# A change to a kernel

A Trainium2 kernel in raw Bass. Each change is traced through the code before it is run; then its result is given, and at the end why.

## The inputs

From the reference program:

~~~python
D_MODEL = 1024
BATCH = 1
SEQ = 1024
DEPTH = 1
DEC_BATCH = 1
DEC_SEQ = 64
PAST_LEN = 512
CHUNK = 64
D_CONV = 1024
CONV_W = 3
N_HEADS = 16
N_KV_HEADS = 4
HEAD_DIM = 64
GQA_GROUP = N_HEADS // N_KV_HEADS
WINDOW = 128
WINDOW_CHUNKS = WINDOW // CHUNK
ROPE_THETA = 10000.0
ATTN_SCALE = HEAD_DIM ** -0.5
N_EXPERTS = 64
TOP_K = 8
N_EXPERT_GROUPS = 8
TOPK_GROUPS = 4
D_EXPERT = 256
D_SHARED = 256
ROUTED_SCALE = 2.5
DISPATCH_BLOCK = 128
EPS = 1e-6
Q_DIM = N_HEADS * HEAD_DIM
KV_DIM = N_KV_HEADS * HEAD_DIM
SPLITS = (D_CONV, D_CONV, D_CONV, Q_DIM, KV_DIM, KV_DIM, D_MODEL, D_MODEL)
D_IN = sum(SPLITS)
kernel_name = 'hybrid_stream_conv_swa_moe_step'
_drawn_inputs = setup_inputs
def setup_inputs(seed: int = 0) -> dict:
    key = jax.random.key(seed)
    ks = jax.random.split(key, 24)
    def nrm(k, shape, s):
        return jax.random.normal(k, shape, jnp.float32) * s
    L = DEPTH
    return {
        'x_prompt': nrm(ks[0], (BATCH, SEQ, D_MODEL), 1.0),
        'x_sample': nrm(ks[1], (DEC_BATCH, DEC_SEQ, D_MODEL), 1.0),
        'cache_k': nrm(ks[2], (L, DEC_BATCH, WINDOW, N_KV_HEADS, HEAD_DIM), 1.0),
        'cache_v': nrm(ks[3], (L, DEC_BATCH, WINDOW, N_KV_HEADS, HEAD_DIM), 1.0),
        'state_conv': nrm(ks[4], (L, DEC_BATCH, CONV_W - 1, D_CONV), 1.0),
        'c_prompt': nrm(ks[5], (BATCH, D_MODEL), 1.0),
        'c_sample': nrm(ks[6], (DEC_BATCH, D_MODEL), 1.0),
        'w_ada': nrm(ks[7], (L, D_MODEL, 6 * D_MODEL), 0.5 * D_MODEL ** -0.5),
        'b_ada': nrm(ks[8], (L, 6 * D_MODEL), 0.02),
        'w_in': nrm(ks[9], (L, D_MODEL, D_IN), D_MODEL ** -0.5),
        'w_conv': nrm(ks[10], (L, CONV_W, D_CONV), CONV_W ** -0.5),
        'w_conv_out': nrm(ks[11], (L, D_CONV, D_MODEL), D_CONV ** -0.5),
        'w_attn_o': nrm(ks[12], (L, Q_DIM, D_MODEL), Q_DIM ** -0.5),
        'attn_sinks': nrm(ks[13], (L, N_HEADS), 0.5),
        'w_mix_out': nrm(ks[14], (L, D_MODEL, D_MODEL), D_MODEL ** -0.5),
        'w_router': nrm(ks[15], (L, D_MODEL, N_EXPERTS), D_MODEL ** -0.5),
        'router_bias': nrm(ks[16], (L, N_EXPERTS), 0.01),
        'w_exp_gate': nrm(ks[17], (L, N_EXPERTS, D_MODEL, D_EXPERT), D_MODEL ** -0.5),
        'w_exp_up': nrm(ks[18], (L, N_EXPERTS, D_MODEL, D_EXPERT), D_MODEL ** -0.5),
        'w_exp_down': nrm(ks[19], (L, N_EXPERTS, D_EXPERT, D_MODEL), D_EXPERT ** -0.5),
        'w_sh_gate': nrm(ks[20], (L, D_MODEL, D_SHARED), D_MODEL ** -0.5),
        'w_sh_up': nrm(ks[21], (L, D_MODEL, D_SHARED), D_MODEL ** -0.5),
        'w_sh_down': nrm(ks[22], (L, D_SHARED, D_MODEL), D_SHARED ** -0.5),
        'final_gain': 1.0 + nrm(ks[23], (D_MODEL,), 0.02),
    }
def setup_inputs(seed=0):
    import zlib
    import numpy as np
    out = dict(_drawn_inputs(seed))
    spreads = {}
    factors = {'attn_sinks': 8.0, 'final_gain': 2.904}
    for name, (base, spread) in spreads.items():
        noise = np.random.default_rng([zlib.crc32(name.encode()), seed]).standard_normal(out[name].shape)
        drawn = base * np.exp(spread * noise) if base else spread * noise
        out[name] = __import__('jax').numpy.asarray(drawn.astype(out[name].dtype))
    for name, factor in factors.items():
        out[name] = (out[name] * factor).astype(out[name].dtype)
    return out
~~~

## The kernel

This version passes the check below. Parts that the changes do not touch are left out, as marked.

~~~python
import numpy as np
import concourse.bass as bass
from concourse import mybir
from contextlib import ExitStack
F32 = mybir.dt.float32
F32R = mybir.dt.float32r
BF16 = mybir.dt.bfloat16
I32 = mybir.dt.int32
ALU = mybir.AluOpType
ACT = mybir.ActivationFunctionType
AX = mybir.AxisListType
P = 128
D = 1024
KT = D // P
SEQ = 1024
DEC = 64
TOK = SEQ + DEC
NT = -(-TOK // P)
PAST = 512
CHUNK = 64
WINDOW = 128
NQ, NKV, HD = 16, 4, 64
HALF = HD // 2
SCALE = HD ** -0.5
NE, TOPK, NG, GS, TOPG = 64, 8, 8, 8, 4
DE = 256
DSH = 256
ROUTED_SCALE = 2.5
EPS = 1e-6
# ... lines 30 to 32 left out
NCH, CH = 4, TOK // 4
# ... lines 34 to 36 left out
NCOL = NBP
# ... lines 38 to 40 left out
SH1, SC1, G1, SH2, SC2, G2 = range(6)
# ... lines 42 to 53 left out
def constants():
# ... lines 55 to 68 left out
    pos = np.concatenate([np.arange(SEQ), PAST + np.arange(NT * P - SEQ)]).astype(np.float32)
    freq = (10000.0 ** (-np.arange(HALF) / HALF)).astype(np.float32)
    ang = (pos[:, None] * freq[None, :]).astype(np.float32).astype(np.float64)
# ... lines 72 to 77 stand in the diff
    def __call__(self, ins):
        self.n += 1
        ins.then_inc(self.sem, 1)
        self.eng.wait_ge(self.sem, self.n)
def rows_of(t):
    return P if t < NT - 1 else TOK - (NT - 1) * P
class Program:
    def __init__(self, nc, I, O):
        self.nc, self.I, self.O = nc, I, O
# ... lines 87 to 89 left out
    def link_of(self, eng, name):
        if name not in self.links:
            self.links[name] = Link(eng, self.kept_sem(f"chain_{name}"))
        self.links[name].eng = eng
        return self.links[name]
# ... lines 95 to 98 left out
    def kept_sem(self, name):
        return self.top.enter_context(self.nc.semaphore(name))
    def clear_old(self, sp):
        for s in self.ended:
            sp.sem_clear(s)
    def end_stage(self):
        for s in self.ended:
            self.nc.release_semaphore(s)
        self.ended, self.of_stage = self.of_stage, []
    def sb(self, name, shape, dt=F32):
        cm = self.nc.sbuf_tensor(name, shape, dt)
        t = cm.__enter__()
        self.live[name] = cm
        return t
    def alias(self, name, shape, dt):
        cm = self.nc.sbuf_tensor(name, shape, dt)
        t = cm.__enter__()
        cm.__exit__(None, None, None)
        return t
# ... lines 118 to 122 left out
    def free(self, *names):
        for n in names:
            self.live.pop(n).__exit__(None, None, None)
    def build(self):
        nc = self.nc
        self.live = {}
        with self.top:
# ... lines 130 to 132 left out
            self.mod_rows = nc.dram_tensor("mod_rows", (96, P), F32, kind="Internal").ap()
            self.h2_rows = nc.dram_tensor("h2_rows", (TOK, D + NE), F32, kind="Internal").ap()
            self.x2_rows = nc.dram_tensor("x2_rows", (TOK, D), F32, kind="Internal").ap()
            self.sum_rows = nc.dram_tensor("sum_rows", (TOK, D), F32, kind="Internal").ap()
# ... lines 137 to 143 left out
            self.ord_e = self.sb("ord_e", [1, NE], I32)
# ... lines 145 to 152 left out
            early_late = self.sb("early_late", [P, NT * D])
            self.mix_room = early_late[:, SHARED:NT * D]
            self.wqkv = early_late[:, 0:2 * KT * 512].rearrange("p (b k n) -> p b k n", b=2, k=KT)
# ... lines 156 to 165 stand in the diff
            self.kT = self.sb("kT", [P, NKV, SEQ + WINDOW + DEC])
            self.V2 = self.sb("V2", [P, 19, KVD])
# ... lines 168 to 181 left out
            self.end_stage()
            self.free("mT", "w_ahead", "fourth", "third", "hT", "early_late")
            self.sb("shared_again", [P, SHARED])
# ... lines 185 to 192 stand in the diff
        nc, I = self.nc, self.I
        S = self.sem
# ... lines 195 to 199 left out
        sq, ms, rt, xn_ready, xt, ev_a, ev_v = map(S, ("n1_sq", "n1_ms", "n1_root", "n1_xn", "n1_xt", "n1_ev_act", "n1_ev_dve"))
        w_loaded = [S(f"wq_loaded{i}") for i in range(2)]
# ... lines 202 to 205 left out
        hT, mod = self.hT, self.modcol
# ... lines 207 to 209 left out
        with ExitStack() as st:
# ... lines 211 to 220 left out
            ss, m, r, ri = (sb(f"n1_{n}", [P, NT]) for n in ("ss", "m", "r", "ri"))
# ... lines 222 to 235 left out
            with nc.Block() as block:
# ... lines 237 to 282 left out
                def _(pool):
                    for t in range(NT):
                        R = rows_of(t)
                        if t >= 3:
                            pool.wait_ge(xn_ready, t - 2)
                        pool.dma_start(x[:R, t % 3, :], self.x_rows(t)).then_inc(x_loaded[t % 3], 16)
# ... lines 289 to 309 left out
                    def transposes(u):
                        cb, t = units[u]
                        R = rows_of(t)
                        pe.wait_ge(roped, u + 1)
                        if u >= 2:
                            pe.wait_ge(q_ev, u - 1)
                        for j in range(4):
                            last = pe.transpose(pt[u % 2][:, j, 0:R], rot[:R, u % 2, j * P:(j + 1) * P], self.ident[:R, :R])
                        last.then_inc(q_t, 1)
# ... lines 319 to 443 left out
                def _(act):
# ... lines 445 to 511 left out
                    act.copy(kT[:, :, SEQ:SEQ + WINDOW], pt[NU % 2][:, :, :]).then_inc(q_ev, 1)
# ... lines 513 to 518 stand in the diff
        h_hi_done, h_lo_done = S("h_hi"), S("h_lo")
        self.branch_w = {"at": self.kept_sem("mg_at_w"), "cv": self.kept_sem("mg_cv_w")}
        hT, hs = self.hT, (self.h_hi, self.h_lo)
# ... lines 522 to 531 left out
        with ExitStack() as st:
            sb = lambda n, s, d=F32: st.enter_context(nc.sbuf_tensor(n, s, d))
            ps = lambda n, s, d=F32: st.enter_context(nc.psum_tensor(n, s, d))
# ... lines 535 to 540 stand in the diff
            es = sb("at_es", [P, 2, 4])
# ... lines 542 to 551 left out
            with nc.Block() as block:
                @block.sync
                def _(sp):
# ... lines 555 to 563 stand in the diff
                def _(pe):
# ... lines 565 to 602 left out
                    scores(1)
# ... lines 604 to 612 stand in the diff
                    link = self.link_of(dve, "dve")
# ... lines 614 to 688 left out
    def conv_branch(self):
        nc, I, O = self.nc, self.I, self.O
        S = self.sem
        LEN = SEQ + DEC + 4
        w_in = I["w_in"][0]
        w_loaded = [self.conv_w, S("cv_w1"), S("cv_w2")]
        small, job, c_read, x_read, b_read, st_t, st_ev, tail_ready, tail_t, tail_ev = map(
            S, ("cv_small", "cv_job", "cv_c_read", "cv_x_read", "cv_b_read", "cv_state_t", "cv_state_ev",
                "cv_tail_ready", "cv_tail_t", "cv_tail_ev"))
# ... lines 698 to 701 left out
        with ExitStack() as st:
# ... lines 703 to 715 left out
            COLS = (C_C, C_X, C_B)
# ... lines 717 to 728 left out
                    def load(i, jj):
                        at = COLS[jj % 3] + jj // 3 * P
                        cols = slice(at, at + P) if isinstance(i, int) and i == 0 else bass.ds(i * 256 + at, P)
                        sp.dma_start(w[jj % 3][:, :, :], w_in[:, cols].rearrange("(k p) n -> p k n", p=P)).then_inc(w_loaded[jj % 3], 16)
# ... lines 733 to 814 left out
                        def link(ins):
                            count[0] += 1
                            ins.then_inc(own, 1)
                            dve.wait_ge(own, i * PER + count[0])
# ... lines 819 to 854 left out
    def branch(self, name, gate_at, out_name, x32, x_hi, x_lo):
        nc, I = self.nc, self.I
        S = self.sem
        first = name == "at"
# ... lines 859 to 861 left out
        if first:
            self.conv_w = self.kept_sem("cv_w0")
        else:
            v = self.hT[:, :, :].rearrange("p k n -> p (k n)")
            self.mix_bc = v[:, 0:6 * D].rearrange("p (g v n) -> p g v n", g=2, v=3)
            self.mix_x = v[:, 6 * D:8 * D].rearrange("p (t n) -> p t n", t=2)
            self.mix_bc_loaded, self.mix_w_loaded = self.kept_sem("mx_bc"), self.kept_sem("mx_w")
            self.mix_x_loaded = [self.kept_sem(f"mx_x{i}") for i in range(2)]
        flat = self.mod_rows.rearrange("r p -> (r p)")
# ... lines 871 to 873 left out
        with ExitStack() as st:
            sb = lambda n, s, d=F32: st.enter_context(nc.sbuf_tensor(n, s, d))
            ps = lambda n, s, d=F32: st.enter_context(nc.psum_tensor(n, s, d))
            wp = [[sb(f"mg_{name}_{o}_{n}", [P, KT, P], F32R) for n in ("hi", "lo")] for o in ("gate", "out")]
            t = sb(f"mg_{name}_t", [P, NCH, CH])
            ph = [ps(f"mg_{name}_ph{i}", [P, 4, 512]) for i in range(2)]
            with nc.Block() as block:
                @block.sync
                def _(sp):
                    self.clear_old(sp)
                    def load(o, i):
                        src, at = ((I["w_in"][0], gate_at), (I[out_name][0], 0))[o]
                        cols = bass.ds(i * P + at, P) if not isinstance(i, int) else slice(i * P + at, i * P + at + P)
                        sp.dma_start(w[:, :, :], src[:, cols].rearrange("(k p) n -> p k n", p=P)).then_inc(loaded, 16)
# ... lines 888 to 971 left out
    def mix_and_route(self):
        nc, I = self.nc, self.I
        S = self.sem
        w_loaded, bc_loaded, x_loaded = self.mix_w_loaded, self.mix_bc_loaded, self.mix_x_loaded
        wr_loaded, mixed, x2_done, sq, ms, rt, h2_ready, t_done, t_ev, lg, sig = map(
# ... lines 977 to 979 left out
        bias_l, chosen, mask_ready, ranked, counted, size_ready, size_rows, order_ready, order_rows, nblk_ready, less_ready, start_done, \
# ... lines 981 to 986 stand in the diff
        hp, hc = self.hot[:, :, 0:P], self.hot[:, :, P:P + NCOL]
        RING = 16
        a_, wdn = self.sh_a, self.sh_wd
        NF = DSH // P
        units = [(c, f) for c in range(NCH) for f in range(NF)]
        EACH = NT * TOPK // (len(units) - 2)
        with ExitStack() as st:
            sb = lambda n, s, d=F32: st.enter_context(nc.sbuf_tensor(n, s, d))
            ps = lambda n, s, d=F32: st.enter_context(nc.psum_tensor(n, s, d))
# ... lines 996 to 1019 left out
            ss, m, r, ri = (sb(f"mx_{n}", [P, NT]) for n in ("ss", "m", "r", "ri"))
# ... lines 1021 to 1069 left out
            with nc.Block() as block:
                @block.sync
                def _(sp):
# ... lines 1073 to 1098 left out
                    for t in range(NT - 3, NT):
                        weights(t)
# ... lines 1101 to 1106 stand in the diff
                        R = rows_of(t)
                        if t >= 2:
# ... lines 1109 to 1225 left out
                def _(dve):
# ... lines 1227 to 1325 left out
                    dve.tensor_copy(lof[:, :], lo[:, :])
                    link(dve.tensor_copy(hif[:, :], hi[:, :]))
# ... lines 1328 to 1334 stand in the diff
                    dve.tensor_tensor(inb[:, :], cmpb[:, :], cmpe[:, :], ALU.subtract).then_inc(cmp_ready, 1)
                    dve.tensor_single_scalar(self.n_pairs[:, :], nbi[:, :], 1, ALU.logical_shift_right)
# ... lines 1337 to 1359 left out
                    link(dve.tensor_scalar(miss[:, :], tabf[:, :], 0.0, NOWHERE, ALU.is_equal, ALU.mult))
                    link(dve.scalar_tensor_tensor(tabf[:, :], tabf[:, :], -1.0, miss[:, :], ALU.add, ALU.add))
# ... lines 1362 to 1371 stand in the diff
        transposed = S("ex_transposed")
        x_hi, x_lo = S("ex_x_hi"), S("ex_x_lo")
        gu_hi, gu_lo, dn_hi, dn_lo = S("ex_gu_hi"), S("ex_gu_lo"), S("ex_dn_hi"), S("ex_dn_lo")
# ... lines 1375 to 1377 left out
        h_hi, h_lo = S("ex_h_hi"), S("ex_h_lo")
# ... lines 1379 to 1408 stand in the diff
            h_f = s_[:, :].rearrange("p (c f) -> p f c", f=NF)
# ... lines 1410 to 1425 left out
            with nc.Block() as block:
                @block.sync
                def _(sp):
                    self.clear_old(sp)
                    def expert(w):
                        return table(sp, self.ord_e, w, NE - 1)
                    def load(p, e, slot):
                        src = srcs[p][bass.ds(e, 1)].rearrange("e (p k) n -> p (e k n)", p=P)
                        if p < 2:
                            dst = stage_gu[:, bass.ds(slot, 1), p * PIECE:(p + 1) * PIECE].rearrange("p s n -> p (s n)")
                        else:
                            dst = stage_dn[:, bass.ds(slot, 1), :].rearrange("p s n -> p (s n)")
                        sp.dma_start(dst, src).then_inc(w_loaded[p], 16)
# ... lines 1439 to 1448 stand in the diff
                        e = expert(i + 2)
                        wait(gu_lo, i * 4 + 4)
                        for p in range(2):
                            wait(w_loaded[p], i * 16 + 32)
                            load(p, e, i % 2)
# ... lines 1454 to 1459 stand in the diff
                    def wait(sem, value):
                        pool.wait_ge(sem, value)
                        pool.sem_inc(turn, 1)
                    def gather(o):
                        pool.indirect_dma_start(xr[o][:, :], None, self.h2_rows, bass.IndirectOffsetOnAxis(ap=ixx[o][:, 0:1], axis=0),
                                                bounds_check=TOK - 1, oob_is_err=False).then_inc(rows_gathered[o], 16)
                    def scatter(o, landed_before, value):
                        wait(y_stored[1 - o], landed_before)
                        wait(y_ready, value)
                        pool.indirect_dma_start(self.sum_rows, bass.IndirectOffsetOnAxis(ap=ixy[o][:, 0:1], axis=0),
                                                y[o][:, :, :].rearrange("p a n -> p (a n)"), None,
                                                bounds_check=TOK - 1, oob_is_err=False,
                                                compute_op=ALU.add).then_inc(y_stored[o], 16)
                    def weight(o, b):
                        e = table(pool, self.blk_e, b, NE - 1)
                        pool.tensor_copy(place_w[:, bass.ds(b, 1)], xr[o][:, bass.ds(e + D, 1)]).then_inc(weights, 1)
# ... lines 1476 to 1488 stand in the diff
                        weight(o, o)
                        pool.wait_ge(idx, 4 + o)
# ... lines 1491 to 1498 stand in the diff
                    pool.wait_ge(idx, 6)
# ... lines 1500 to 1512 left out
                    wait(idx, m * 4 + 3)
                    scatter(1, m * 16 + 16, m * 4 + 6)
                    wait(rows_gathered[0], m * 16 + 16)
# ... lines 1516 to 1521 stand in the diff
                    def rows(o, landed, lo_value):
                        pe.wait_ge(rows_gathered[o], landed)
# ... lines 1524 to 1545 left out
                    def downs(b, ordinal):
                        slot = ordinal % 2
                        pe.wait_ge(h_lo, b + 3)
                        for j in range(2):
                            pe.wait_ge(dn_lo, ordinal * 2 + (j + 1))
                            pe.wait_ge(y_ready, b * 2 + (j + 5))
                            for f in range(NF):
                                for a, c in PASSES:
                                    w = wdn[c][:, bass.ds(slot, 1), f * D + j * 512:f * D + (j + 1) * 512].rearrange("p s n -> p (s n)")
# ... lines 1555 to 1574 stand in the diff
                    hiddens(0)
# ... lines 1576 to 1585 left out
                    with pe.Fori(0, m - 1) as q:
                        for o in range(2):
# ... lines 1588 to 1593 stand in the diff
                    def split_gu(ordinal, slot):
                        act.wait_ge(w_loaded[0], ordinal * 16 + 16)
                        act.wait_ge(w_loaded[1], ordinal * 16 + 16)
                        for q in range(NQ4):
                            act.copy(gu_piece(0, slot, q), gu_raw(slot, q)).then_inc(gu_hi, 1)
                    def split_dn(ordinal, slot):
                        act.wait_ge(w_loaded[2], ordinal * 16 + 16)
                        for j in range(2):
                            act.copy(dn_piece(0, slot, j), dn_raw(slot, j)).then_inc(dn_hi, 1)
                    def columns(b):
                        for r in range(2):
                            act.wait_ge(transposed, b * 2 + (r + 1))
                            act.copy(xT[0][:, 4 * r:4 * r + 4, :], pt[r][:, :, :]).then_inc(x_hi, 1)
                    def y_out(o, b, landed):
                        act.wait_ge(y_stored[o], landed)
                        for j in range(2):
                            act.wait_ge(down, b * 2 + (j + 5))
                            act.copy(y[o][:, j, :], py[j][:, :]).then_inc(y_ready, 1)
                    def sigmoid(b):
                        act.wait_ge(gate_up, b + 1)
                        act.activation(s_[:, :], pgu[:, 0:DE], ACT.Sigmoid).then_inc(sig_done, 1)
# ... lines 1615 to 1645 stand in the diff
                            columns(b + 2)
# ... lines 1647 to 1655 left out
                    with act.Fori(0, m - 1) as q:
                        for o in range(2):
# ... lines 1658 to 1663 stand in the diff
                    def split_gu(ordinal, slot):
                        for q in range(NQ4):
                            dve.wait_ge(gu_hi, ordinal * 4 + (q + 1))
                            dve.tensor_tensor(gu_piece(1, slot, q), gu_raw(slot, q), gu_piece(0, slot, q).bitcast(F32),
                                              ALU.subtract).then_inc(gu_lo, 1)
                    def split_dn(ordinal, slot):
                        for j in range(2):
                            dve.wait_ge(dn_hi, ordinal * 2 + (j + 1))
                            dve.tensor_tensor(dn_piece(1, slot, j), dn_raw(slot, j), dn_piece(0, slot, j).bitcast(F32),
                                              ALU.subtract).then_inc(dn_lo, 1)
                    def columns(b):
                        for r in range(2):
                            dve.wait_ge(x_hi, b * 2 + (r + 1))
                            dve.tensor_tensor(xT[1][:, 4 * r:4 * r + 4, :], pt[r][:, :, :], xT[0][:, 4 * r:4 * r + 4, :].bitcast(F32),
                                              ALU.subtract).then_inc(x_lo, 1)
                    def silu(b):
# ... lines 1680 to 1684 left out
                        dve.tensor_tensor(s_[:, :], s_[:, :], pgu[:, DE:2 * DE], ALU.mult).then_inc(hidden, 1)
                    def hiddens(b):
                        dve.wait_ge(h_hi, b + 1)
                        dve.tensor_tensor(hT[1][:, :, :], ph[:, :, :], hT[0][:, :, :].bitcast(F32), ALU.subtract).then_inc(h_lo, 1)
# ... lines 1689 to 1704 stand in the diff
                            columns(b + 2)
# ... lines 1706 to 1709 left out
                        if not last:
                            following = table(dve, self.blk_split, b + 1, NE - 1)
                            with dve.If(following >= 1):
                                split_dn(following, following % 2)
                    with dve.Fori(0, m - 1) as q:
# ... lines 1715 to 1803 stand in the diff
def kernel(**inputs):
# ... lines 1805 to 1819 left out
~~~

## The check

Each version is built for the chip and then run in the instruction-level simulator with its race detector on. The run must end, and the outputs must be finite and agree with the reference within bounds. A version can fail by a data race, a semaphore race, a deadlock, NaN or inf, wrong values, a read of memory that it has not written, or a refusal by the build. The simulator fills memory that was never written with NaN and refuses most reads of bytes that still belong to an earlier tile.

## Change 1, to the kernel above

~~~diff
--- before.py
+++ after.py
@@ -72,6 +72,8 @@
     for at, f in ((C_COS, np.cos), (C_SIN, np.sin)):
         c[:, at:at + NT * HALF] = f(ang).reshape(NT, P, HALF).transpose(1, 0, 2).reshape(P, -1)
     return c
+PIECE = KT * DE
+GU_AT = 3 * D
 class Link:
     def __init__(self, eng, sem):
         self.eng, self.sem, self.n = eng, sem, 0
@@ -156,10 +158,14 @@
             self.oT = early_late[:, 0:KT * TOK].rearrange("p (k n) -> p k n", k=KT)
             self.mix_room = early_late[:, SHARED:NT * D]
             self.cv_room = early_late[:, :]
+            self.stage_dn = self.alias("ex_stage_dn", [P, 2, PIECE], F32)
             self.h_lo, self.hT = self.both("hT", [P, KT, TOK])
             self.oT_hi, self.cT = self.both("third", [P, KT, TOK])
             self.qT = self.cT[:, :, :].rearrange("p k n -> p (k n)").rearrange("p (n h q) -> p n h q", n=17, q=CHUNK)
             self.cT_lo, self.h2T = self.oT_hi, self.cT
+            self.sb("ahead_of_stage_gu", [P, GU_AT])
+            self.stage_gu = self.alias("ex_stage_gu", [P, 2, 2 * PIECE], F32)
+            self.free("ahead_of_stage_gu")
             self.h_hi, self.mix_w = self.both("fourth", [P, KT, TOK])
             self.w_ahead = self.sb("w_ahead", [P, KT, P])
             self.n1_work = self.alias("n1_work", [P, 6, D], F32)
@@ -185,8 +191,6 @@
             self.experts()
             self.end_stage()
             self.free("shared_again")
-            self.combine()
-            self.end_stage()
     def x_rows(self, t):
         return self.I["x_prompt"][0, t * P:(t + 1) * P, :] if t < NT - 1 else self.I["x_sample"][0]
     def front(self):
@@ -513,6 +517,7 @@
     def attention(self):
         nc, I = self.nc, self.I
         S = self.sem
+        zero_set, zeroed = S("zero_set"), S("sums_zeroed")
         sk, sc_done, mx, sexp, pn, t1d, ev, od, oev = map(
             S, ("sink_loaded", "at_scores", "at_max", "at_exp", "at_probs", "at_t", "at_ev",
                 "at_o", "at_oev"))
@@ -535,6 +540,7 @@
             sink_ld = sb("sink_ld", [P, NQ])
             sink = sb("sink", [P, 8])
             nsink = sb("nsink", [P, 8])
+            zero = sb("zero", [P, 256])
             m = sb("at_m", [P, 2, 4])
             nm = sb("at_nm", [P, 2, 4])
             ds_ = sb("at_ds", [P, 2, 4])
@@ -555,9 +561,16 @@
                     self.clear_old(sp)
                     sp.dma_start(sink_ld[:, :], I["attn_sinks"][0].partition_broadcast(P)).then_inc(sk, 16)
                     self.load_ahead(sp, I["w_in"][0], slice(C_GA, C_GA + P), self.branch_w["at"])
+                    sp.wait_ge(zero_set, 1)
+                    for t in range(NT):
+                        R = rows_of(t)
+                        sp.dma_start(self.sum_rows[t * P:t * P + R, :].rearrange("r (a n) -> r a n", n=256),
+                                     zero[:R, :].unsqueeze(1).to_broadcast([R, D // 256, 256])).then_inc(zeroed, 16)
+                    sp.wait_ge(zeroed, 16 * NT)
                     sp.wait_ge(sk, 16)
                 @block.gpsimd
                 def _(pool):
+                    pool.memset(zero[:, :], 0.0).then_inc(zero_set, 1)
                     for k in range(KT):
                         pool.tensor_copy(hs[0][:, k, :], hT[:, k, :]).then_inc(h_hi_done, 1)
                 @block.tensor
@@ -604,9 +617,9 @@
                     for u in range(len(units)):
                         if u + 2 < len(units):
                             scores(u + 2)
+                        transposes(u)
                         if u:
                             values(u - 1)
-                        transposes(u)
                     values(len(units) - 1)
                 @block.vector
                 def _(dve):
@@ -981,6 +994,8 @@
             cmp_ready, eb_done, hot, hot_used = map(
                 S, ("rt_bias", "rt_chosen", "rt_mask", "rt_ranked", "rt_counted", "rt_size_ready", "rt_size_rows", "rt_order_ready",
                     "rt_order_rows", "rt_nblk", "rt_less", "rt_start", "rt_cmp", "rt_eb", "rt_hot", "rt_hot_used"))
+        order_known = S("rt_order_known")
+        self.first_w = [self.kept_sem(f"ex_w{i}") for i in range(3)]
         sh_loaded, sh_prod, sh_sig, sh_gated, sh_done = map(S, ("sh_w", "sh_prod", "sh_sig", "sh_gated", "sh_done"))
         con, mT, h2T = self.con, self.mT, self.h2T
         place_x = self.place_x
@@ -1101,6 +1116,20 @@
                     for v in (x2_stored, h2_stored, wd_stored):
                         sp.wait_ge(v[0], 16 * ((NT + 1) // 2))
                         sp.wait_ge(v[1], 16 * (NT // 2))
+                    sp.wait_ge(order_known, 1)
+                    sp.wait_ge(mixed, NT)
+                    sp.wait_ge(h2_ready, NT)
+                    raw_gu = self.stage_gu[:, 0, :]
+                    raw_dn = self.stage_dn[:, :, :].rearrange("p s n -> p (s n)")
+                    for w in range(2):
+                        e = sp.value_load(self.ord_e[0:1, w:w + 1], min_val=0, max_val=NE - 1)
+                        src = [I[n][0][bass.ds(e, 1)].rearrange("e (p k) n -> p (e k n)", p=P) for n in ("w_exp_gate", "w_exp_up", "w_exp_down")]
+                        if w:
+                            sp.wait_ge(self.first_w[2], 16)
+                        else:
+                            for a in range(2):
+                                sp.dma_start(raw_gu[:, a * PIECE:(a + 1) * PIECE], src[a]).then_inc(self.first_w[a], 16)
+                        sp.dma_start(raw_dn[:, w * PIECE:(w + 1) * PIECE], src[2]).then_inc(self.first_w[2], 16)
                 @block.tensor
                 def _(pe):
                     def mix(t):
@@ -1328,7 +1357,7 @@
                     link(dve.tensor_copy(startc[:, :], psc[:, 0:1]))
                     link(dve.tensor_tensor(endc[:, :], startc[:, :], nblk[:, :], ALU.add))
                     link(dve.tensor_scalar(nbi[:, :], pst[0:1, 0:1], 1.0, None, ALU.add))
-                    dve.tensor_copy(self.ord_e[:, :], small[0:1, exp_at:exp_at + NE])
+                    dve.tensor_copy(self.ord_e[:, :], small[0:1, exp_at:exp_at + NE]).then_inc(order_known, 1)
                     link(dve.tensor_scalar(cmpb[:, :], con[0:NE, C_IB:C_IB + NBP], startc[:, 0:1], None, ALU.is_ge))
                     dve.sem_inc(cmp_ready, 1)
                     link(dve.tensor_scalar(cmpe[:, :], con[0:NE, C_IB:C_IB + NBP], endc[:, 0:1], None, ALU.is_ge))
@@ -1362,10 +1391,15 @@
                     link(dve.tensor_scalar(tabf[:, :], tabf[:, :], NOWHERE, None, ALU.min))
                     link(dve.tensor_copy(place_x[:, :], tabf[:, :]))
     def experts(self):
-        nc, I = self.nc, self.I
+        nc, I, O = self.nc, self.I, self.O
         S = self.sem
         NF = DE // P
-        w_loaded = [S(f"ex_w{i}") for i in range(3)]
+        w_loaded = self.first_w
+        filled, ahead, all_stored = S("ex_filled"), S("cb_ahead"), S("cb_all_stored")
+        sum_loaded, o_stored = [S(f"cb_y{t}") for t in range(NT)], [S(f"cb_st{i}") for i in range(3)]
+        eps_set, scaled, tail_sum, gated, x3, rt, o_ready = map(
+            S, ("cb_eps", "cb_scaled", "cb_tail_sum", "cb_gated", "cb_x3", "cb_root", "cb_out"))
+        flat = self.mod_rows.rearrange("r p -> (r p)")
         rows_gathered, y_stored = ([self.kept_sem(f"ex_{n}{i}") for i in range(2)] for n in ("rows_gathered", "y_stored"))
         sp_turn = S("ex_sp_turn")
         idx, turn = S("ex_index"), S("ex_turn")
@@ -1379,30 +1413,42 @@
         y_ready = S("ex_y_ready")
         srcs = (I["w_exp_gate"][0], I["w_exp_up"][0], I["w_exp_down"][0])
         weights = S("ex_weights")
-        sh_down, sh_out, sh_stored = S("sh_down"), S("sh_out"), [S(f"sh_stored{i}") for i in range(2)]
         a_, sh_wd = self.sh_a, self.sh_wd
         place_x, place_w = self.place_x, self.place_w
         with ExitStack() as st:
             sb = lambda n, s, d=F32: st.enter_context(nc.sbuf_tensor(n, s, d))
             ps = lambda n, s, d=F32: st.enter_context(nc.psum_tensor(n, s, d))
-            PIECE = KT * DE
-            stage_gu = sb("ex_stage_gu", [P, 2, 2 * PIECE])
-            stage_dn = sb("ex_stage_dn", [P, 2, PIECE])
+            xr = [sb(f"ex_rows{i}", [P, D + NE]) for i in range(2)]
+            xT = [sb(f"ex_xT_{n}", [P, KT, P], F32R) for n in ("hi", "lo")]
+            hT = [sb(f"ex_hT_{n}", [P, NF, P], F32R) for n in ("hi", "lo")]
+            s_ = sb("ex_s", [P, DE])
+            stage_dn, stage_gu = self.stage_dn, self.stage_gu
+            sb("ex_stage_dn_place", [P, 2, PIECE])
+            cb_room = self.alias("cb_room", [P, (NT + 6) * D], F32)
             wgu = [sb(f"ex_wgu_{n}", [P, 2, KT, 2 * DE], F32R) for n in ("hi", "lo")]
+            sb("ex_stage_gu_place", [P, 2, 2 * PIECE])
             wdn = [sb(f"ex_wdn_{n}", [P, 2, NF * D], F32R) for n in ("hi", "lo")]
-            xr = [sb(f"ex_rows{i}", [P, D + NE]) for i in range(2)]
+            y = [sb(f"ex_y{i}", [P, 2, 512]) for i in range(2)]
             ixx = [sb(f"ex_index_gather{i}", [P, 1], I32) for i in range(2)]
             ixy = [sb(f"ex_index_scatter{i}", [P, 1], I32) for i in range(2)]
-            xT = [sb(f"ex_xT_{n}", [P, KT, P], F32R) for n in ("hi", "lo")]
-            s_ = sb("ex_s", [P, DE])
-            hT = [sb(f"ex_hT_{n}", [P, NF, P], F32R) for n in ("hi", "lo")]
-            y = [sb(f"ex_y{i}", [P, 2, 512]) for i in range(2)]
+            ss, r, ri = (sb(f"cb_{n}", [P, NT]) for n in ("ss", "r", "ri"))
+            eps = sb("cb_eps", [P, 1])
+            landed = sb("ex_landed", [1, 2])
             pt = [ps(f"ex_pt{i}", [P, 4, P]) for i in range(2)]
             pgu = ps("ex_pgu", [P, 2 * DE])
             py = [ps(f"ex_py{j}", [P, 512]) for j in range(2)]
             ph_bank = ps("ex_ph", [P, 512])
             ph = ph_bank[:, 0:NF * P].rearrange("p (f n) -> p f n", f=NF)
-            psh = (py, (pgu, ph_bank))
+            ptail = [ps(f"cb_p{j}", [P, 512]) for j in range(2)]
+            psum = [[v[:, :, :].rearrange("p a n -> p (a n)") for v in pt]] + [[v[:, :] for v in pair] for pair in ((pgu, ph_bank), ptail, py)]
+            raw_gu = stage_gu[:, :, :].rearrange("p s n -> p (s n)")
+            raw_dn = stage_dn[:, :, :].rearrange("p s n -> p (s n)")
+            x2 = [raw_gu[:, t * D:(t + 1) * D] for t in range(NT - 1)] + [raw_dn[:, 0:D]]
+            gain, g2b = raw_dn[:, D:2 * D], raw_dn[:, 2 * D:4 * D].rearrange("p (g n) -> p g n", g=2)
+            sums = [cb_room[:, t * D:(t + 1) * D] for t in range(NT)]
+            out_rows = cb_room[:, NT * D:(NT + 3) * D].rearrange("p (i n) -> p i n", n=D)
+            junk = cb_room[:, (NT + 3) * D:(NT + 4) * D]
+            wd_prompt = cb_room[:, (NT + 4) * D:(NT + 6) * D].rearrange("p (f n) -> p f n", n=D)
             PASSES = ((0, 0), (0, 1), (1, 0))
             NQ4 = 4
             xr_k = [v[:, 0:D].rearrange("p (c k) -> p k c", k=KT) for v in xr]
@@ -1439,10 +1485,8 @@
                     def wait(sem, value):
                         sp.wait_ge(sem, value)
                         sp.sem_inc(sp_turn, 1)
-                    first, second = expert(0), expert(1)
-                    for p in range(3):
-                        load(p, first, 0)
-                    for p in range(3):
+                    second = expert(1)
+                    for p in range(2):
                         sp.wait_ge(w_loaded[p], 16)
                         load(p, second, 1)
                     with sp.Fori(0, NE - 2) as i:
@@ -1454,6 +1498,28 @@
                         wait(dn_lo, i * 2 + 2)
                         wait(w_loaded[2], i * 16 + 32)
                         load(2, e, i % 2)
+                    def put(dst, src):
+                        sp.dma_start(dst, src).then_inc(ahead, 16)
+                    sp.wait_ge(dn_lo, NE * 2)
+                    for g in range(2):
+                        at = (g * 48 + G2 * 8) * P
+                        put(g2b[:, g, :], flat[at:at + D].partition_broadcast(P))
+                    put(gain, I["final_gain"].partition_broadcast(P))
+                    put(x2[NT - 1][:DEC, :], self.x2_rows[SEQ:TOK, :])
+                    sp.wait_ge(gu_lo, NE * NQ4)
+                    for t in range(NT - 1):
+                        put(x2[t], self.x2_rows[t * P:(t + 1) * P, :])
+                    sp.wait_ge(all_stored, 1)
+                    for t in range(NT):
+                        R = rows_of(t)
+                        sp.dma_start(sums[t][:R, :], self.sum_rows[t * P:t * P + R, :]).then_inc(sum_loaded[t], 16)
+                    for t in range(NT):
+                        R = rows_of(t)
+                        dst = O["y_prompt"][0, t * P:(t + 1) * P, :] if t < NT - 1 else O["y_sample"][0]
+                        sp.wait_ge(o_ready, t + 1)
+                        sp.dma_start(dst, out_rows[:R, t % 3, :]).then_inc(o_stored[t % 3], 16)
+                    for i in range(3):
+                        sp.wait_ge(o_stored[i], 16 * (NT // 3))
                 @block.gpsimd
                 def _(pool):
                     m = pairs_of(pool)
@@ -1476,13 +1542,15 @@
                     def index(t, b):
                         pool.tensor_copy(t[:, :], place_x[:, bass.ds(b, 1)]).then_inc(idx, 1)
                     for o in range(2):
-                        pool.dma_start(xr[o][:, :], self.h2_rows[0:P, :]).then_inc(y_stored[o], 16)
                         index(ixx[o], o)
+                        pool.memset(xr[o][:, :], 0.0).then_inc(filled, 1)
+                        pool.wait_ge(idx, 1 + o)
+                        pool.wait_ge(filled, 1 + o)
+                        gather(o)
                     index(ixy[0], 0)
-                    pool.wait_ge(idx, 3)
                     for o in range(2):
-                        pool.wait_ge(y_stored[o], 16)
-                        gather(o)
+                        pool.dma_start(landed[:, o:o + 1], self.h2_rows[0:1, 0:1]).then_inc(y_stored[o], 16)
+                    pool.memset(eps[:, :], EPS).then_inc(eps_set, 1)
                     for o in range(2):
                         pool.wait_ge(rows_gathered[o], 16)
                         index(ixx[o], 2 + o)
@@ -1491,8 +1559,6 @@
                         pool.wait_ge(weights, 1 + o)
                         pool.wait_ge(transposed, 2 + 2 * o)
                         gather(o)
-                    pool.wait_ge(sh_stored[0], 16 * ((NT + 1) // 2))
-                    pool.wait_ge(sh_stored[1], 16 * (NT // 2))
                     pool.wait_ge(rows_gathered[0], 32)
                     index(ixx[0], 4)
                     weight(0, 2)
@@ -1516,6 +1582,7 @@
                     wait(rows_gathered[1], m * 16 + 16)
                     wait(y_stored[0], m * 16 + 16)
                     wait(y_stored[1], m * 16 + 16)
+                    pool.sem_inc(all_stored, 1)
                 @block.tensor
                 def _(pe):
                     m = pairs_of(pe)
@@ -1555,20 +1622,22 @@
                                     last = pe.matmul(py[j][:, :], hT[a][:, f, :], w, start=(f == 0 and (a, c) == PASSES[0]),
                                                      stop=(f == NF - 1 and (a, c) == PASSES[-1]))
                             last.then_inc(down, 1)
-                    def shared_down(t):
-                        R = rows_of(t)
-                        if t >= 2:
-                            pe.wait_ge(sh_out, 2 * t - 2)
+                    def last_sums(t):
+                        R = rows_of(t)
+                        pe.wait_ge(scaled, 2 if t == NT - 1 else 1)
+                        if t == 3:
+                            pe.wait_ge(y_ready, m * 4 + 6)
+                        if t >= 4:
+                            pe.wait_ge(x3, t - 3)
+                        wd = sh_wd if t == NT - 1 else wd_prompt
                         for j in range(2):
+                            cols = slice(j * 512, (j + 1) * 512)
                             for f in range(NF):
-                                last = pe.matmul(psh[t % 2][j][:R, :], a_[:, f, t * P:t * P + R], sh_wd[:, f, j * 512:(j + 1) * 512],
-                                                 start=(f == 0), stop=(f == NF - 1))
-                            last.then_inc(sh_down, 1)
-                    for t in range(NT):
-                        shared_down(t)
+                                pe.matmul(psum[t % 4][j][:R, :], a_[:, f, t * P:t * P + R], wd[:, f, cols], start=(f == 0), stop=False)
+                            last = pe.matmul(psum[t % 4][j][:R, :], self.ident[:R, :R], x2[t][:R, cols], start=False, stop=True)
+                        last.then_inc(tail_sum, 1)
                     pe.sem_inc(y_ready, 6)
                     pe.sem_inc(down, 4)
-                    pe.wait_ge(sh_out, 2 * NT - 2)
                     rows(0, 16, None)
                     gates(0, 0, 0)
                     rows(1, 16, 3)
@@ -1588,6 +1657,9 @@
                             step(q * 2 + o, (o, q * 16 + 32, q * 4 + (2 * o + 5)))
                     step(m * 2 - 2)
                     downs(m * 2 - 1, pe.snap(before, min_val=0, max_val=NE - 1))
+                    pe.wait_ge(ahead, 16 * (NT + 3))
+                    for t in range(NT):
+                        last_sums(t)
                 @block.scalar
                 def _(act):
                     m = pairs_of(act)
@@ -1615,31 +1687,17 @@
                     def hiddens(b):
                         act.wait_ge(h_transposed, b + 1)
                         act.copy(hT[0][:, :, :], ph[:, :, :]).then_inc(h_hi, 1)
-                    def shared_out(t):
-                        R = rows_of(t)
-                        if t >= 2:
-                            act.wait_ge(sh_stored[t % 2], 16 * (t // 2))
-                        for j in range(2):
-                            act.wait_ge(sh_down, 2 * t + j + 1)
-                            act.copy(y[t % 2][:R, j, :], psh[t % 2][j][:R, :]).then_inc(sh_out, 1)
-                        act.wait_ge(sh_out, 2 * t + 2)
-                        act.dma_start(self.sum_rows[t * P:t * P + R, :], y[t % 2][:R, :, :].rearrange("p a n -> p (a n)")).then_inc(sh_stored[t % 2], 16)
-                    for t in range(NT):
-                        shared_out(t)
-                        if t == NT - 3:
-                            split_gu(0, 0)
+                    split_gu(0, 0)
+                    columns(0)
                     split_dn(0, 0)
-                    columns(0)
                     split_gu(1, 1)
-                    split_dn(1, 1)
-                    act.wait_ge(sh_stored[0], 16 * ((NT + 1) // 2))
-                    act.wait_ge(sh_stored[1], 16 * (NT // 2))
                     sigmoid(0)
                     columns(1)
                     after = table(act, self.blk_split, 1, NE - 1)
                     with act.If(after >= 1):
                         split_gu(after, after % 2)
                     hiddens(0)
+                    split_dn(1, 1)
                     def step(o, b, landed, last=False):
                         sigmoid(b + 1)
                         if not last:
@@ -1658,6 +1716,13 @@
                             step(o, q * 2 + o, q * 16 + 16)
                     step(0, m * 2 - 2, m * 16, True)
                     y_out(1, m * 2 - 1, m * 16)
+                    link = self.link_of(act, "act")
+                    act.wait_ge(eps_set, 1)
+                    for t in range(NT):
+                        R = rows_of(t)
+                        act.wait_ge(x3, t + 1)
+                        link(act.activation(junk[:R, :], sums[t][:R, :], ACT.Square, accum_out=ss[:R, t:t + 1]))
+                        act.activation(r[:R, t:t + 1], ss[:R, t:t + 1], ACT.Sqrt, bias=eps[:R, 0:1], scale=1.0 / D).then_inc(rt, 1)
                 @block.vector
                 def _(dve):
                     m = pairs_of(dve)
@@ -1689,16 +1754,16 @@
                     dve.sem_inc(x_lo, 2)
                     dve.sem_inc(h_lo, 2)
                     split_gu(0, 0)
+                    columns(0)
                     split_dn(0, 0)
-                    columns(0)
                     split_gu(1, 1)
-                    split_dn(1, 1)
                     silu(0)
                     columns(1)
                     after = table(dve, self.blk_split, 1, NE - 1)
                     with dve.If(after >= 1):
                         split_gu(after, after % 2)
                     hiddens(0)
+                    split_dn(1, 1)
                     def step(b, last=False):
                         silu(b + 1)
                         if not last:
@@ -1715,89 +1780,33 @@
                         for o in range(2):
                             step(q * 2 + o)
                     step(m * 2 - 2, True)
-    def combine(self):
-        nc, I, O = self.nc, self.I, self.O
-        S = self.sem
-        g2_loaded = [S("cb_g2_prompt"), S("cb_g2_sample")]
-        gl, sq, ms, rt, gated, x3, o_ready = map(S, ("cb_gain", "cb_sq", "cb_ms", "cb_root", "cb_gated", "cb_x3", "cb_out"))
-        y_loaded = [S(f"cb_y{i}") for i in range(4)]
-        o_stored = [S("cb_st0"), S("cb_st1")]
-        x2_loaded = [S(f"cb_x2_{t}") for t in range(4)]
-        flat = self.mod_rows.rearrange("r p -> (r p)")
-        with ExitStack() as st:
-            sb = lambda n, s, d=F32: st.enter_context(nc.sbuf_tensor(n, s, d))
-            x2 = sb("cb_x2", [P, NT, D])
-            gain = sb("cb_gainb", [P, D])
-            g2b = sb("cb_g2b", [P, 2, D])
-            y = sb("cb_y", [P, 4, D])
-            junk = sb("cb_junk", [P, D])
-            o = sb("cb_o", [P, 2, D])
-            ss, m, r, ri = (sb(f"cb_{n}", [P, NT]) for n in ("ss", "m", "r", "ri"))
-            with nc.Block() as block:
-                @block.sync
-                def _(sp):
-                    self.clear_old(sp)
-                    def gate_rows(g):
-                        at = (g * 48 + G2 * 8) * P
-                        sp.dma_start(g2b[:, g, :], flat[at:at + D].partition_broadcast(P)).then_inc(g2_loaded[g], 16)
-                    gate_rows(0)
-                    for t in range(NT):
-                        R = rows_of(t)
-                        if t == 1:
-                            sp.dma_start(gain[:, :], I["final_gain"].partition_broadcast(P)).then_inc(gl, 16)
-                        if t == 3:
-                            gate_rows(1)
-                        if t >= 4:
-                            sp.wait_ge(x3, t - 3)
-                        sp.dma_start(y[:R, t % 4, :], self.sum_rows[t * P:t * P + R, :]).then_inc(y_loaded[t % 4], 16)
-                        sp.dma_start(x2[:R, t, :], self.x2_rows[t * P:t * P + R, :]).then_inc(x2_loaded[t % 4], 16)
-                        if t >= 4:
-                            self.store_out(sp, t - 4, o, o_ready, o_stored)
-                    for t in range(NT - 4, NT):
-                        self.store_out(sp, t, o, o_ready, o_stored)
-                    sp.wait_ge(o_stored[0], 16 * ((NT + 1) // 2))
-                    sp.wait_ge(o_stored[1], 16 * (NT // 2))
-                @block.vector
-                def _(dve):
                     link = self.link_of(dve, "dve")
                     def out(t):
                         R = rows_of(t)
                         dve.wait_ge(rt, t + 1)
                         link(dve.reciprocal(ri[:R, t:t + 1], r[:R, t:t + 1]))
-                        dve.wait_ge(gl, 16)
-                        if t >= 2:
-                            dve.wait_ge(o_stored[t % 2], 16 * (t // 2))
-                        dve.scalar_tensor_tensor(o[:R, t % 2, :], x2[:R, t, :], ri[:R, t:t + 1], gain[:R, :], ALU.mult, ALU.mult).then_inc(o_ready, 1)
+                        if t >= 3:
+                            dve.wait_ge(o_stored[t % 3], 16 * (t // 3))
+                        dve.scalar_tensor_tensor(out_rows[:R, t % 3, :], sums[t][:R, :], ri[:R, t:t + 1], gain[:R, :],
+                                                 ALU.mult, ALU.mult).then_inc(o_ready, 1)
+                    dve.wait_ge(ahead, 16 * (NT + 3))
+                    gate = [g2b[:, g, :].unsqueeze(1).to_broadcast([P, NF, D]) for g in range(2)]
+                    dve.tensor_tensor(wd_prompt[:, :, :], sh_wd[:, :, :], gate[0], ALU.mult).then_inc(scaled, 1)
+                    dve.wait_ge(scaled, 1)
+                    dve.tensor_tensor(sh_wd[:, :, :], sh_wd[:, :, :], gate[1], ALU.mult).then_inc(scaled, 1)
                     for t in range(NT):
                         R = rows_of(t)
-                        g = int(t == NT - 1)
-                        v = y[:R, t % 4, :]
-                        dve.wait_ge(g2_loaded[g], 16)
-                        dve.wait_ge(y_loaded[t % 4], 16 * (t // 4 + 1))
-                        dve.tensor_tensor(v, v, g2b[:R, g, :], ALU.mult).then_inc(gated, 1)
+                        v = sums[t][:R, :]
+                        dve.wait_ge(sum_loaded[t], 16)
+                        dve.tensor_tensor(v, v, g2b[:R, int(t == NT - 1), :], ALU.mult).then_inc(gated, 1)
                         dve.wait_ge(gated, t + 1)
-                        dve.wait_ge(x2_loaded[t % 4], 16 * (t // 4 + 1))
-                        dve.tensor_tensor(x2[:R, t, :], x2[:R, t, :], v, ALU.add).then_inc(x3, 1)
+                        dve.wait_ge(tail_sum, t + 1)
+                        for j in range(2):
+                            last = dve.tensor_tensor(v[:, j * 512:(j + 1) * 512], v[:, j * 512:(j + 1) * 512], psum[t % 4][j][:R, :], ALU.add)
+                        last.then_inc(x3, 1)
                         if t:
                             out(t - 1)
-                        dve.wait_ge(sq, t + 1)
-                        dve.tensor_scalar(m[:R, t:t + 1], ss[:R, t:t + 1], 1.0 / D, EPS, ALU.mult, ALU.add).then_inc(ms, 1)
                     out(NT - 1)
-                @block.scalar
-                def _(act):
-                    link = self.link_of(act, "act")
-                    for t in range(NT):
-                        R = rows_of(t)
-                        act.wait_ge(x3, t + 1)
-                        link(act.activation(junk[:R, :], x2[:R, t, :], ACT.Square, accum_out=ss[:R, t:t + 1]))
-                        act.sem_inc(sq, 1)
-                        act.wait_ge(ms, t + 1)
-                        act.activation(r[:R, t:t + 1], m[:R, t:t + 1], ACT.Sqrt).then_inc(rt, 1)
-    def store_out(self, sp, t, o, o_ready, o_stored):
-        R = rows_of(t)
-        dst = self.O["y_prompt"][0, t * P:(t + 1) * P, :] if t < NT - 1 else self.O["y_sample"][0]
-        sp.wait_ge(o_ready, t + 1)
-        sp.dma_start(dst, o[:R, t % 2, :]).then_inc(o_stored[t % 2], 16)
 _OUTS = [("y_prompt", (1, SEQ, D)), ("y_sample", (1, DEC, D)), ("prompt_conv", (1, 1, 2, D)),
          ("prompt_k", (1, 1, WINDOW, NKV, HD)), ("prompt_v", (1, 1, WINDOW, NKV, HD)),
          ("sample_conv", (1, 1, 2, D)), ("sample_k", (1, 1, WINDOW, NKV, HD)), ("sample_v", (1, 1, WINDOW, NKV, HD))]
~~~

### Trace

1. Hunks in order.
 - Module level: `PIECE = KT * DE` = 2048 and `GU_AT = 3 * D` = 3072 floats.
 - `build`: aliases `ex_stage_dn` (after `early_late`) and `ex_stage_gu` (after `third` plus GU_AT); `combine()` is dropped.
 - `attention`: `zero_set`, `zeroed` and tile `zero`; nine DMAs zero `sum_rows`; `transposes(u)` now precedes `values(u - 1)`.
 - `mix_and_route`: `order_known`, kept `first_w`, and an SP prefetch of experts 0 and 1.
 - `experts` setup: reordered tiles, `cb_room`, `ptail`, new semaphores.
 - SP: shorter prologue, then tail loads and stores.
 - Pool: memset of `xr`, early gathers, `landed` DMAs, `all_stored`.
 - PE: `shared_down` replaced by `last_sums`.
 - ACT and DVE: split order changed, combine tail moved in.

2. Do the aliases hit the experts' places? The printed views give `sh_a` 2·1088 = 2176 floats and `sh_wd` 2·1024 = 2048, so SHARED comes to 4224 if it holds those two. Then `xr` 2·1088 = 2176, `xT` 2048, `hT` 512 and `s_` 256 sum to 4992. 4224 + 4992 = 9216 = NT·D, the end of `early_late`, where `ex_stage_dn` was taken. Next 4096 for the place tile and 16384 for `wgu` reach 29696. The early side gives 9216 + 8704 + 8704 + 3072 = 29696. Both aliases coincide with their reservations.

3. `cb_room` is 15·1024 = 15360 floats, taken where `wgu` (16384) then lands, so it stays inside `wgu`. Stage growth is only `ss`, `r`, `ri`, `eps` and `landed`, about a hundred bytes before padding; attention adds 1 KiB. Neither total can be formed from the printed lines. PSUM: `pt` 2, `pgu` 1, `py` 2, `ph` 1, `ptail` 2 = 8 banks, exactly the count that the Trainium skill's PSUM page gives.

4. Zeroing: Pool's memset raises `zero_set`; SP waits for 1 and issues nine DMAs, the last with R = 64. `wait_ge(zeroed, 16 * NT)` is 144, the full count. Every row of `sum_rows` is written before any accumulate, which happens stages later. The removed `sh_stored` waits protected a writer that no longer exists.

5. PE swap: can PE wait for probabilities that need `values(u - 1)`? For u = 1 the new order is scores(3), transposes(1), values(0); for u = 2 it is scores(4), transposes(2), values(1). values(0) still precedes transposes(2), so two alternating transposed buffers remain protected by PE order; at the end transposes(last), values(last-1), values(last). The function bodies and the DVE and ACT loops are left out. No printed line forms a cycle; this remains a residual risk.

6. Prefetch: which live bytes does it overwrite? Slot 0 of `stage_gu` covers floats 3072 to 7168 of `fourth`, holding `mix_w`; SP waits `mixed` for NT. `stage_dn` covers floats 0 to 4096 of `hT`, holding `mix_bc`; SP waits `h2_ready` for NT. `mix_x` begins at 6144, outside it. The increments of those two semaphores are left out, so the waits appear suitable but the per-tile count is not visible. `ord_e` is published by `order_known` before `value_load`.

7. Semaphore counts of the prefetch: `first_w[0]` and `[1]` get 16. `first_w[2]` gets 16, SP waits 16, then the second piece makes 32. In experts SP waits 16 for p = 0, 1 and loads ordinal 1, making 32. Trip i = 0 waits 32 on each before adding ordinal 2; trip 61 waits 1008 and brings each to 1024. `first_w` is a kept semaphore, so `clear_old` does not touch it. The slots match: `w * PIECE` is slot w of `stage_dn`.

8. ACT/DVE prologue: ACT does gu0, columns 0, dn0, gu1, sigmoid 0, columns 1, conditional gu, hiddens 0, dn1; DVE follows the same order with silu. Could the conditional split of ordinal 2 need dn1? SP's trip 0 loads its gate and up pieces after `gu_lo` 4 and `w_loaded` 32; neither needs dn1. Its down load needs `dn_lo` 2, from dn0. dn1 then comes before step 0's following split, so down ordinals stay in order. No cycle.

9. Pool: `idx` goes 1, wait 1; 2, wait 2; then 3 for `ixy[0]`. The later waits 4, 5 and 6 match indices 4, 5 and 6, and 6 covers `ixy[0]`. Memset to gather is closed by `filled` 1 and 2, so rows skipped by bounds hold zeros. The own-parity wait on `y_stored[o]` is gone: can a scatter's increments mix with the `landed` DMA's? `y_out` waits `y_stored[o]` at 16 (q = 0) before copying y, and `scatter` waits `y_ready`. That chain puts the full 16 before the scatter, answering the Trainium skill's DMA page warning about two DMAs in flight on one semaphore.

10. SP tail: it waits `dn_lo` 128 before writing `raw_dn` and `gu_lo` 256 before `raw_gu`. The loop already requires `gu_lo` 248, hence 62 ordinals split. Are the last two split? With 1088·8 = 8704 assignments over 64 experts, about 136 each, an empty expert is very unlikely, and `blk_split` drives the remaining splits; its table construction is left out. `ahead` gets 2 + 1 + 1 + 8 = 12 DMAs, 192, equal to `16 * (NT + 3)`.

11. Reuse of `wgu`: DVE writes `wd_prompt` after its last silu, which depends on `gate_up`, so PE's gate reads are finished. SP writes `sums` after `all_stored`, raised once both `y_stored` reach m·16 + 16; those scatters depend on the last downs. Expert splits are over by `gu_lo` 256. ACT's `junk` follows its last sigmoid and `x3`. All overlaps have an order.

12. PE tail banks: tile 0 uses `pt`, whose readers finished at `x_lo` before the last gates. Tile 1 uses `pgu` and `ph_bank`; `downs(2m-1)` waits `h_lo` at 2m + 2, past all hidden reads. Tile 2 uses `ptail`. Tile 3 uses `py` and waits `y_ready` at 4m + 6, after the last evacuation. Tile 4 waits `x3` 1, tile 8 waits 5, each the release of its previous owner. Each group starts with `start=True` in its own bank and ends with the identity product.

13. Tail operands and values: DVE forms `wd_prompt`, waits `scaled` 1, then scales `sh_wd` in place; tile 8 waits for 2. The result is sums·g2 + a·(wd·g2) + x2, the gated residual. The add takes one PSUM input. In-place `gated` is awaited, and the second add carries `x3` on the in-order Vector queue. ACT's link orders `ss` before Sqrt; `eps_set` orders the bias. `EPS` inside Sqrt equals the former mean plus EPS.

14. Stores: tile 3 reuses slot 0 and waits `o_stored[0]` 16; tile 8 waits `o_stored[2]` 32. SP's final waits are 48 each, three stores per slot. All sum loads precede the stores, so SP does not hold back DVE's inputs.

15. Weighing: no failure follows from the printed lines. The riskiest new access is the prefetch into live mixing storage; `sp.wait_ge(mixed, NT)` and `sp.wait_ge(h2_ready, NT)` are the lines that close it. The remaining doubt lies in the hidden counts of those semaphores and the attention bodies. The forecast is a pass.

Verdict before the run: it passes the check (chance of passing: 77 in 100).

### Result

The version passed the check. It also gave the right result on a Trainium2 chip.

## Why change 1 passed

A near version read memory that it had not written, or went out of bounds:

~~~text
RuntimeError: Attempt to read data for sbuf tensor ex_stage_gu (id: 119) accessed memory that's potentially conflicting with
  - fourth (line 112, 
~~~

From that version to this one:

~~~diff
--- before.py
+++ after.py
@@ -159,8 +159,12 @@
             self.mix_room = early_late[:, SHARED:NT * D]
             self.cv_room = early_late[:, :]
+            self.stage_dn = self.alias("ex_stage_dn", [P, 2, PIECE], F32)
             self.h_lo, self.hT = self.both("hT", [P, KT, TOK])
             self.oT_hi, self.cT = self.both("third", [P, KT, TOK])
             self.qT = self.cT[:, :, :].rearrange("p k n -> p (k n)").rearrange("p (n h q) -> p n h q", n=17, q=CHUNK)
             self.cT_lo, self.h2T = self.oT_hi, self.cT
+            self.sb("ahead_of_stage_gu", [P, GU_AT])
+            self.stage_gu = self.alias("ex_stage_gu", [P, 2, 2 * PIECE], F32)
+            self.free("ahead_of_stage_gu")
             self.h_hi, self.mix_w = self.both("fourth", [P, KT, TOK])
             self.w_ahead = self.sb("w_ahead", [P, KT, P])
@@ -873,5 +877,4 @@
         else:
             v = self.hT[:, :, :].rearrange("p k n -> p (k n)")
-            self.mix_bc_x = v
             self.mix_bc = v[:, 0:6 * D].rearrange("p (g v n) -> p g v n", g=2, v=3)
             self.mix_x = v[:, 6 * D:8 * D].rearrange("p (t n) -> p t n", t=2)
@@ -1117,6 +1120,6 @@
                     sp.wait_ge(mixed, NT)
                     sp.wait_ge(h2_ready, NT)
-                    raw_gu = self.mix_w[:, :, :].rearrange("p k n -> p (k n)")[:, GU_AT:GU_AT + 2 * PIECE]
-                    raw_dn = self.mix_bc_x[:, 0:2 * PIECE]
+                    raw_gu = self.stage_gu[:, 0, :]
+                    raw_dn = self.stage_dn[:, :, :].rearrange("p s n -> p (s n)")
                     for w in range(2):
                         e = sp.value_load(self.ord_e[0:1, w:w + 1], min_val=0, max_val=NE - 1)
@@ -1420,8 +1423,9 @@
             hT = [sb(f"ex_hT_{n}", [P, NF, P], F32R) for n in ("hi", "lo")]
             s_ = sb("ex_s", [P, DE])
-            stage_dn = sb("ex_stage_dn", [P, 2, PIECE])
+            stage_dn, stage_gu = self.stage_dn, self.stage_gu
+            sb("ex_stage_dn_place", [P, 2, PIECE])
             cb_room = self.alias("cb_room", [P, (NT + 6) * D], F32)
             wgu = [sb(f"ex_wgu_{n}", [P, 2, KT, 2 * DE], F32R) for n in ("hi", "lo")]
-            stage_gu = sb("ex_stage_gu", [P, 2, 2 * PIECE])
+            sb("ex_stage_gu_place", [P, 2, 2 * PIECE])
             wdn = [sb(f"ex_wdn_{n}", [P, 2, NF * D], F32R) for n in ("hi", "lo")]
             y = [sb(f"ex_y{i}", [P, 2, 512]) for i in range(2)]
~~~

The riskiest spot is the early load of expert weights into bytes that the mixing stage used. The near version wrote them through `self.mix_w`, a view of `fourth`, and `self.mix_bc_x`, a view of `hT`. It then read them as new tensors `ex_stage_gu` and `ex_stage_dn`. The message names the pair `ex_stage_gu` and `fourth`: the bytes still belonged to `fourth`. The same fault for `ex_stage_dn` is likely, not run.

Here `self.stage_gu` and `self.stage_dn` are made once in `build`. The prefetch writes `raw_gu = self.stage_gu[:, 0, :]` and the matching `raw_dn`, and `stage_dn, stage_gu = self.stage_dn, self.stage_gu` makes the experts read the same tensors. The two `_place` tiles only keep the room. The offsets agree: 9216 floats for `ex_stage_dn`, 29696 for `ex_stage_gu`, if SHARED is 4224.

`sp.wait_ge(mixed, NT)` and `sp.wait_ge(h2_ready, NT)` hold the writes back, and `order_known` covers `ord_e`. The deciding rule, that a read must not find bytes of an earlier tile, comes from the check and the message. The chip has no names; the near version there is not run.

The trace in hindsight. The forecast was right. Step 2 did the address half: 4224 + 4992 = 9216 and 9216 + 4096 + 16384 = 29696, matching the early side. It did not say that the prefetch must also write under the tensor name that the experts read, which is what the near version broke. Step 15 put the greatest risk on the two waits instead. Steps 2, 5, 6 and 10 rested partly on left-out lines: SHARED and `both`, the attention bodies, the increments of `mixed` and `h2_ready`, and the `blk_split` table. The pass settles these for the run in the simulator, and the right chip result supports them there.

To carry over. When a prefetch writes a later stage's buffer inside storage of a live tile, check that writer and reader use the same tensor, that its offset equals the room reserved later, and that waits cover the old tile's last readers.
